# A change to a kernel

A Trainium2 kernel in raw Bass for eight cores. Each change is traced through the code before it is run; then its result is given, and at the end why.

## The inputs

From the reference program:

~~~python
D_MODEL = 1024
BATCH = 1
SEQ = 512
DEPTH = 2
ATT_HEADS = 8
ATT_KV_HEADS = 2
HEAD_DIM = 64
WINDOW = 128
ROT_DIM = HEAD_DIM // 4
ROPE_THETA = 500000.0
SGU_GROUPS = 8
SGU_GROUP_DIM = 64
CHUNK = 128
CONV_WIDTH = 3
CONV_DIM = D_MODEL
D_FF = 2816
PLE_DIM = 256
N_EVEN = (DEPTH + 1) // 2
N_ODD = DEPTH // 2
ALPHA = (2 * DEPTH) ** 0.25
BETA = (8 * DEPTH) ** -0.25
LN_EPS = 1e-5
Q_W = ATT_HEADS * HEAD_DIM
KV_W = ATT_KV_HEADS * HEAD_DIM
SGU_W = SGU_GROUPS * SGU_GROUP_DIM
AB_IN = Q_W + 2 * KV_W + 2 * SGU_W
AB_OUT = Q_W + SGU_W
kernel_name = "hybrid_gmlp_swa_shortconv_deepnorm"
_drawn_inputs = setup_inputs
def setup_inputs(seed: int = 0) -> dict:
    key = jax.random.key(seed)
    ks = jax.random.split(key, 24)
    nrm = jax.random.normal
    f32 = jnp.float32
    x = nrm(ks[0], (BATCH, SEQ, D_MODEL), f32)
    p = nrm(ks[1], (DEPTH, BATCH, SEQ, PLE_DIM), f32)
    offset = jax.random.randint(ks[2], (BATCH, 1), 0, 4096, dtype=jnp.int32)
    positions = offset + jnp.arange(SEQ, dtype=jnp.int32)[None, :]
    ln_g = 1.0 + 0.02 * nrm(ks[3], (DEPTH, 3, D_MODEL), f32)
    ln_b = 0.02 * nrm(ks[4], (DEPTH, 3, D_MODEL), f32)
    ffn_w_gate = nrm(ks[5], (DEPTH, 2, D_MODEL, D_FF), f32) * D_MODEL ** -0.5
    ffn_w_up = nrm(ks[6], (DEPTH, 2, D_MODEL, D_FF), f32) * D_MODEL ** -0.5
    ffn_w_down = nrm(ks[7], (DEPTH, 2, D_FF, D_MODEL), f32) * (D_FF ** -0.5 * BETA)
    ab_w_in = nrm(ks[8], (N_EVEN, D_MODEL, AB_IN), f32) * D_MODEL ** -0.5
    ab_sinks = nrm(ks[9], (N_EVEN, ATT_HEADS), f32)
    sgu_ln_g = 1.0 + 0.02 * nrm(ks[10], (N_EVEN, SGU_W), f32)
    sgu_ln_b = 0.02 * nrm(ks[11], (N_EVEN, SGU_W), f32)
    sgu_w_s = nrm(ks[12], (N_EVEN, SGU_GROUPS, CHUNK, CHUNK), f32) * CHUNK ** -0.5
    sgu_b_s = 1.0 + 0.1 * nrm(ks[13], (N_EVEN, SGU_GROUPS, CHUNK), f32)
    ab_w_out = nrm(ks[14], (N_EVEN, AB_OUT, D_MODEL), f32) * (AB_OUT ** -0.5 * BETA)
    sc_w_in = nrm(ks[15], (N_ODD, D_MODEL, 3 * CONV_DIM), f32) * D_MODEL ** -0.5
    sc_conv_w = nrm(ks[16], (N_ODD, CONV_WIDTH, CONV_DIM), f32) * CONV_WIDTH ** -0.5
    sc_w_out = nrm(ks[17], (N_ODD, CONV_DIM, D_MODEL), f32) * (CONV_DIM ** -0.5 * BETA)
    ple_w_proj = nrm(ks[18], (DEPTH, PLE_DIM, D_MODEL), f32) * PLE_DIM ** -0.5
    ple_w_gate = nrm(ks[19], (DEPTH, D_MODEL, D_MODEL), f32) * D_MODEL ** -0.5
    return {"x": x, "p": p, "positions": positions, "ln_g": ln_g, "ln_b": ln_b,
            "ffn_w_gate": ffn_w_gate, "ffn_w_up": ffn_w_up, "ffn_w_down": ffn_w_down,
            "ab_w_in": ab_w_in, "ab_sinks": ab_sinks, "sgu_ln_g": sgu_ln_g, "sgu_ln_b": sgu_ln_b,
            "sgu_w_s": sgu_w_s, "sgu_b_s": sgu_b_s, "ab_w_out": ab_w_out,
            "sc_w_in": sc_w_in, "sc_conv_w": sc_conv_w, "sc_w_out": sc_w_out,
            "ple_w_proj": ple_w_proj, "ple_w_gate": ple_w_gate}
def setup_inputs(seed=0):
    import zlib
    import numpy as np
    out = dict(_drawn_inputs(seed))
    spreads = {}
    factors = {'ab_sinks': 8.0, 'sgu_ln_g': 8.0, 'sgu_ln_b': 8.0, 'sgu_b_s': 3.789}
    for name, (base, spread) in spreads.items():
        noise = np.random.default_rng([zlib.crc32(name.encode()), seed]).standard_normal(out[name].shape)
        drawn = base * np.exp(spread * noise) if base else spread * noise
        out[name] = __import__('jax').numpy.asarray(drawn.astype(out[name].dtype))
    for name, factor in factors.items():
        out[name] = (out[name] * factor).astype(out[name].dtype)
    return out
~~~

## The kernel

This version passes the check below. Parts that the changes do not touch are left out, as marked.

~~~python
from contextlib import ExitStack
import concourse.bass as bass
import numpy as np
from concourse import mybir
F32 = mybir.dt.float32
F32R = mybir.dt.float32r
I32 = mybir.dt.int32
ALU = mybir.AluOpType
ACT = mybir.ActivationFunctionType
AX = mybir.AxisListType
P = 128
CORES = 8
SEQ = 512
OWN = SEQ // CORES
HALO = 2
MAIN = OWN + HALO
EARLY = 128
WIN = EARLY + MAIN
D = 1024
# ... lines 20 to 25 stand in the diff
FT = D_FF // P
FJOBS = FT // 2
SLAB = 2048
RAW = 12
GROWN = 3
# ... lines 31 to 33 left out
PLE_T = 256 // P
HEADS, KV, HEAD_DIM = 8, 2, 64
QT = HEADS * HEAD_DIM // P
GROUPS, GROUP_DIM = 8, 64
CHUNK = WINDOW = 128
ROT, ROT_HALF = 16, 8
# ... lines 40 to 46 left out
    first, n = {}, 0
    for layer in range(DEPTH):
        for half in range(2):
# ... lines 50 to 58 left out
        for name, count in (("ple_proj", 1), ("ple_gate", 4)):
# ... lines 60 to 63 left out
    slot, after, load = [], [], []
# ... lines 65 to 80 left out
    scale = 2.0 ** (11 - np.floor(np.log2(rest)))
    c2 = float(np.floor(rest * scale) / scale)
    return c1, c2, float(TWO_PI - c1 - c2)
def build_program(nc, weights, xT, pT, positions, ln_gb, sinks, sgu_gb, sgu_wT, sgu_b, conv_w,
                  consts, att_mask, sgu_mask, starts, outT):
    FIRST, N_SLABS = plan_slabs()
# ... lines 87 to 89 left out
    with ctx:
        def sb(name, shape, dt=F32):
            return ctx.enter_context(nc.sbuf_tensor(name, shape, dt))
        def sem(name):
            return ctx.enter_context(nc.semaphore(name))
# ... lines 95 to 109 left out
        x_hi, x_lo = x_parts[:, :, 0, :], x_parts[:, :, 1, :]
        first_size, main_size = padded(4 * FT * WIN), padded(4 * FT * MAIN)
        at = place("inner_space", max(2 * first_size, 2 * main_size + 4 * GROWN * SLAB) // 4)
# ... lines 113 to 124 left out
        normed = {"E": nc.alloc_sbuf_tensor_at("normed_E", [P, D], F32, offset=normed_at), "M": sb("normed_M", [P, D])}
        low_rows = nc.alloc_sbuf_tensor_at("low_rows", [P, QUADS, HALF], F32R, offset=normed_at)
        stats6 = {g: sb(f"stats6_{g}", [P, 2, 6]) for g in "EM"}
        stats2 = {g: sb(f"stats2_{g}", [P, 2]) for g in "EM"}
        dev = {g: sb(f"dev_{g}", [P, 2]) for g in "EM"}
        shift = {g: sb(f"shift_{g}", [P, 1]) for g in "EM"}
# ... lines 131 to 137 left out
        gb = sb("gb", [P, 2, 3 * DEPTH, DT])
        p_raw = sb("p_raw", [P, DEPTH * PLE_T * MAIN])
        p_hi, p_lo = sb("p_hi", [P, DEPTH * PLE_T * MAIN], F32R), sb("p_lo", [P, DEPTH * PLE_T * MAIN], F32R)
        nsink = sb("nsink", [P, HEADS])
        amask = sb("amask", [P, WIN])
        spatial = {g: sb(f"spatial_{g}", [P, GROUPS, MAIN]) for g in "EM"}
# ... lines 144 to 156 left out
        vz = {g: sb(f"vz_{g}", [P, KV, P]) for g in "EM"}
# ... lines 158 to 168 left out
        ple_s, ple_t = conv_c, conv_cz
        bank = [ctx.enter_context(nc.psum_tensor(f"bank{b}", [P, 512], F32)) for b in range(8)]
        loaded = [sem(f"loaded{s}") for s in range(RAW + GROWN)]
        hi_ready, lo_ready, slab_used = sem("hi_ready"), sem("lo_ready"), sem("slab_used")
# ... lines 173 to 182 left out
        xT_ready = {g: [sem(f"xT_ready_{g}{h}") for h in range(QUADS)] for g in "EM"}
        x_hi_ready = {g: [sem(f"x_hi_ready_{g}{h}") for h in range(QUADS)] for g in "EM"}
        x_lo_ready = {g: [sem(f"x_lo_ready_{g}{h}") for h in range(QUADS)] for g in "EM"}
# ... lines 186 to 190 left out
        low_copied = sem("low_copied")
# ... lines 192 to 198 stand in the diff
        k_rotated, q_rotated, k_turned, q_turned = (sem(n) for n in ("k_rotated", "q_rotated", "k_turned", "q_turned"))
# ... lines 200 to 213 left out
        gate_copied, gate_whole = sem("gate_copied"), sem("gate_whole")
        sig_ready, ple_ready, ple_turned = sem("sig_ready"), sem("ple_ready"), sem("ple_turned")
        TOK = {"E": EARLY, "M": MAIN, "O": OWN}
        AT = {"E": 0, "M": EARLY, "O": EARLY + HALO}
        WIDE_BANKS = ((0, 1), (2, 3))
# ... lines 219 to 227 stand in the diff
        PT_BANKS, PV_BANK, MIX_BANK, SGUT_BANK = {"E": (0, 2), "M": (4, 6)}, 0, 1, 2
        AHEAD = 2
# ... lines 230 to 236 stand in the diff
            return "EM" if (layer, half) == (0, 0) else "M"
        def x_banks(layer, half):
# ... lines 239 to 246 stand in the diff
        def quad(buf, h, g):
            return buf[:, h * PER:(h + 1) * PER, AT[g]:AT[g] + TOK[g]]
        def high_cols(g):
            return slice(AT[g], AT[g] + TOK[g]) if g != "O" else slice(0, OWN)
        def x_high(k, g):
            return x_hi[:, k, high_cols(g)]
        def x_low(k, g):
            return x_lo[:, k, high_cols(g)] if g != "O" else x_hi[:, k, OWN:2 * OWN]
        def inner_quad(buf, h):
            return buf[:, h * PER:(h + 1) * PER, :]
        def first_parts(k, g):
            return cols(first_o_hi, k, g), cols(first_o_lo, k, g)
        def main_parts(k, g):
# ... lines 260 to 265 stand in the diff
            k, src = slice(2 * j, 2 * j + 2), tiles(TURN_BANK, 2, MAIN)
# ... lines 267 to 311 left out
            nc.gpsimd.tensor_tensor(sv["E"][:, :], sv["E"][:, :], sgu_gain[:, 0:HALF], ALU.mult).then_inc(v_chain, 1)
            pool.wait_ge(v_chain, 1)
            nc.gpsimd.tensor_tensor(sv["E"][:, :], sv["E"][:, :], sgu_gain[:, HALF:2 * HALF], ALU.add).then_inc(v_normed_E, 1)
        @block.scalar
        def _(act):
            done, warmed = [0], [0]
            def split_to(last):
                for n in range(done[0], min(last + 1, N_SLABS)):
                    act.wait_ge(loaded[SLOT[n]], 16 * SLOT_LOAD[n])
                    if n >= RING:
                        act.wait_ge(slab_used, n - RING + 1)
                    nc.scalar.activation(w_hi[:, n % RING, :], raw[SLOT[n]][:, :], ACT.Copy).then_inc(hi_ready, 1)
                    done[0] = n + 1
            def warm(func):
                nc.scalar.activation(warm_tile[:, warmed[0]:warmed[0] + 1], eps[:, 0:1], func)
                warmed[0] += 1
# ... lines 328 to 377 left out
            def ffn(layer, half):
                n0, count = FIRST["up", layer, half], FJOBS * (2 * layer + half - 1)
                def inner_high(j):
                    act.wait_ge(inner_turned, count + j + 1)
                    dst, _, src = inner_places(layer, half, j)
                    nc.scalar.activation(dst, src, ACT.Copy).then_inc(inner_hi, 1)
                for j in range(FJOBS):
                    last = n0 + 2 * j + 1
                    split_to(last + 2)
                    act.wait_ge(slab_used, last + 1)
                    if j >= 2:
                        act.wait_ge(inner_ready, count + j - 1)
                    nc.scalar.activation(gate[0:MAIN, j % 2, :], bank[UP_BANK[j % 2]][0:MAIN, 0:256],
                                         ACT.Silu).then_inc(silu_ready, 1)
                    if j > 0:
                        inner_high(j - 1)
                split_to(FIRST["down", layer, half] + 4)
                inner_high(FJOBS - 1)
                split_to(FIRST["down", layer, half] + 8)
                warm(ACT.Sqrt)
            def packed_ffn(layer, half):
# ... lines 399 to 408 left out
                def inner_high(j):
                    act.wait_ge(inner_turned, count + j + 1)
                    dst, _, src = inner_places(layer, half, j)
# ... lines 412 to 424 left out
                warm(ACT.Sqrt)
            def deviation(g, i):
# ... lines 427 to 473 stand in the diff
                for i, g in enumerate("ME"):
                    split_to(sv_first + i)
                    act.wait_ge(*((main_kv_done, 1) if g == "M" else (slab_used, kv + 1)))
                    for head in range(KV):
                        c = slice(head * HEAD_DIM, (head + 1) * HEAD_DIM)
                        nc.scalar.activation(vz[g][0:TOK[g], head, c], bank[KV_BANKS[g]][0:TOK[g], P + c.start:P + c.stop],
                                             ACT.Copy).then_inc(vz_ready, 1)
                split_to(su_rest)
                act.wait_ge(q_turned, 1)
                nc.scalar.activation(qT[:, :, :], tiles(QT_BANK, QT, MAIN), ACT.Copy).then_inc(qT_ready, 1)
# ... lines 484 to 558 left out
            def embedding(layer):
                n0, n, packed = FIRST["ple_gate", layer], TOK[PLE_GROUP[layer]], PLE_GROUP[layer] == "O"
                for h in range(QUADS):
# ... lines 562 to 570 stand in the diff
                    warm(ACT.Silu)
# ... lines 572 to 581 left out
        def _(dve):
            done, chain = [0], [0]
            def link(ins):
                chain[0] += 1
                ins.then_inc(dve_chain, 1)
                dve.wait_ge(dve_chain, chain[0])
            def split_to(last):
                for n in range(done[0], min(last + 1, N_SLABS)):
                    dve.wait_ge(hi_ready, n + 1)
                    s = n % RING
                    nc.vector.tensor_tensor(w_lo[SLOT[n]][:, :], raw[SLOT[n]][:, :], w_hi[:, s, :].bitcast(F32),
                                            ALU.subtract).then_inc(lo_ready, 1)
                    done[0] = n + 1
            def low(dst, whole, high, signal):
                nc.vector.tensor_tensor(dst, whole, high.bitcast(F32), ALU.subtract).then_inc(signal, 1)
# ... lines 597 to 662 left out
            def ffn(layer, half):
                n0, count = FIRST["up", layer, half], FJOBS * (2 * layer + half - 1)
                def inner_low(j):
                    dve.wait_ge(inner_hi, count + j + 1)
                    high, dst, src = inner_places(layer, half, j)
                    low(dst, src, high, inner_lo)
                for j in range(FJOBS):
                    split_to(n0 + 2 * j + 3)
                    if j >= 2:
                        dve.wait_ge(inner_turned, count + j - 1)
                    dve.wait_ge(silu_ready, count + j + 1)
                    nc.vector.scalar_tensor_tensor(out=inner[0:MAIN, j % 2, :], in0=gate[0:MAIN, j % 2, :],
                                                   scalar=FFN_SCALE, in1=bank[UP_BANK[j % 2]][0:MAIN, 256:512],
                                                   op0=ALU.mult, op1=ALU.mult).then_inc(inner_ready, 1)
                    if j > 0:
                        inner_low(j - 1)
                split_to(FIRST["down", layer, half] + 4)
                inner_low(FJOBS - 1)
            def packed_ffn(layer, half):
                n0, count = FIRST["up", layer, half], FJOBS * (2 * layer + half - 1)
                def product(j):
                    if j >= 2:
                        dve.wait_ge(inner_turned, count + j - 1)
                    dve.wait_ge(silu_ready, count + j + 1)
                    nc.vector.scalar_tensor_tensor(out=inner[0:OWN, j % 2, :], in0=gate[0:OWN, j % 2, :],
                                                   scalar=FFN_SCALE, in1=bank[PACKED_UP_BANK[j % 3]][0:OWN, 256:512],
                                                   op0=ALU.mult, op1=ALU.mult).then_inc(inner_ready, 1)
                def inner_low(j):
                    dve.wait_ge(inner_hi, count + j + 1)
                    high, dst, src = inner_places(layer, half, j)
                    low(dst, src, high, inner_lo)
                for j in range(FJOBS + 1):
                    split_to(n0 + 2 * j + 3)
                    if j > 0:
                        product(j - 1)
                    split_to(n0 + 2 * j + 4)
                    if j > 1:
                        inner_low(j - 2)
                split_to(FIRST["down", layer, half] + 4)
                inner_low(FJOBS - 1)
            def statistics(g, parts):
                for i, part in parts:
                    ins = nc.vector.bn_stats(stats6[g][0:TOK[g], i, :], part)
                return ins
            def aggregate(g, parts, signal):
                n = TOK[g]
                nc.vector.bn_aggr(stats2[g][0:n, :], stats6[g][0:n, 0:parts, :]).then_inc(signal, 1)
# ... lines 710 to 715 stand in the diff
                return buf[:, 2 * p:2 * p + 2, AT[g]:AT[g] + TOK[g]]
            def split_half(h, r):
                steps = HALF_STEPS[h]
                dve.wait_ge(xT_ready["M"][h], steps * r)
                nc.vector.tensor_copy(quad(x_hi, h, "M"), quad(x, h, "M")).then_inc(x_hi_ready["M"][h], steps)
                dve.wait_ge(x_hi_ready["M"][h], steps * r)
                nc.vector.tensor_tensor(quad(x_lo, h, "M"), quad(x, h, "M"), quad(x_hi, h, "M").bitcast(F32),
                                        ALU.subtract).then_inc(x_lo_ready["M"][h], steps)
            def sum_statistics(g, banks, h):
# ... lines 725 to 733 stand in the diff
                        link(nc.vector.tensor_tensor(sums(g, banks, h), bank[banks[g][h]][0:OWN, :],
# ... lines 735 to 737 left out
                    else:
                        dve.wait_ge(*((main_summed, 1) if first else (slab_used, last + 1)))
                whole_sums(0)
                sum_statistics(g, banks, 0)
                whole_sums(1)
# ... lines 743 to 778 stand in the diff
                    link(sum_statistics("E", banks, 1))
                    aggregate("E", QUADS, var_ready["E"])
                    dve.wait_ge(std_ready["E"], 1)
                    scale_and_shift("E", shift_ready["E"])
                    split_to(last + 4)
# ... lines 784 to 790 stand in the diff
                c, sn = (t[0:n, "EM".index(g), :].unsqueeze(1).broadcast_to([n, heads, ROT]) for t in (cos, sin))
# ... lines 792 to 796 left out
                ins = nc.vector.tensor_tensor(d[:, :, 0:ROT], d[:, :, 0:ROT], t, ALU.add)
                ins.then_inc(signal, 1)
# ... lines 799 to 843 left out
                    nc.vector.tensor_copy(probsT["M"][0:m, g, :],
                                          bank[PT_BANKS["M"][g]][0:m, 0:QT * MAIN]).then_inc(probsT_M, 1)
# ... lines 846 to 909 left out
            def embedding(layer):
                n0, r, g = FIRST["ple_gate", layer], X_OF["ple", layer], PLE_GROUP[layer]
                n = TOK[g]
                for h in range(QUADS):
                    c = slice(h * HALF, (h + 1) * HALF)
                    split_to(n0 + 3 + h)
                    dve.wait_ge(sig_ready, QUADS * layer + h + 1)
# ... lines 917 to 923 stand in the diff
            for layer in range(DEPTH):
# ... lines 925 to 932 left out
        def _(pe):
            def three_passes(out, a_hi, a_lo, n, c, start, stop):
# ... lines 935 to 958 stand in the diff
                for g in groups:
# ... lines 960 to 982 left out
            def two_passes(out, packed, high, n, c, start, stop):
# ... lines 984 to 988 left out
                    last = product()
# ... lines 990 to 1006 stand in the diff
                nc.tensor.matmul(bank[b][0:OWN, :], ident_r[:, OWN:2 * OWN], low_rows[:, i, :],
                                 start=False, stop=True,
                                 skip_group_check=True).then_inc(signal, 1)
# ... lines 1010 to 1022 left out
            def turn(out, src, n, width=P):
                return nc.tensor.transpose(out, src, ident[0:n, 0:n])
# ... lines 1025 to 1033 left out
            def first_down():
# ... lines 1035 to 1043 left out
                    out_slab(n0 + d, d, slabs, banks, "M", first_parts, main_summed if d == slabs - 1 else None)
# ... lines 1045 to 1051 stand in the diff
                    nc.tensor.matmul(bank[IDLE_BANK][:, 0:WIN], kz[:, 0, 0:P], kz[:, 1, :], start=True, stop=True)
                for f in range(FT):
# ... lines 1054 to 1057 left out
                    for i, b in enumerate(WIDE_BANKS[f % 2]):
                        for k in range(DT):
# ... lines 1060 to 1070 left out
                            last = nc.tensor.matmul(bank[b][:, 0:WIN], w_lo[SLOT[f]][:, c], x_hi[:, k, :],
# ... lines 1072 to 1078 stand in the diff
                    if j >= 1:
                        pe.wait_ge(inner_lo, count + j)
                    for kk in range(2):
                        last = turn(bank[TURN_BANK][:, kk * MAIN:(kk + 1) * MAIN],
                                    inner[0:MAIN, j % 2, kk * P:(kk + 1) * P], MAIN)
                    last.then_inc(inner_turned, 1)
# ... lines 1085 to 1095 stand in the diff
                    add_low_rows(PACKED_UP_BANK[j % 3], 0, up_whole)
                def turn_inner(j):
                    pe.wait_ge(inner_ready, count + j + 1)
                    if j >= 1:
                        pe.wait_ge(inner_lo, count + j)
# ... lines 1101 to 1103 left out
                    last.then_inc(inner_turned, 1)
# ... lines 1105 to 1111 stand in the diff
                        turn_inner(j - 2)
                    packed_x_slab(n0 + 2 * j + 1, 1, PACKED_UP_BANK[j % 3], refresh if j == 0 else None)
                for d in range(FT // 2):
                    pe.wait_ge(inner_lo, count + d + 1)
# ... lines 1116 to 1121 left out
                        turn_inner(FJOBS - 1)
# ... lines 1123 to 1146 stand in the diff
                x_slab(sv_first, 0, SV_BANKS, "E")
# ... lines 1148 to 1153 left out
                turn(bank[KT_BANK][:, EARLY:WIN], kq["kM"][0:m, :], m).then_inc(k_turned, 1)
                x_slab(sv_first, 0, SV_BANKS, "M").then_inc(slab_used, 1)
# ... lines 1156 to 1204 left out
            def conv_mixer():
# ... lines 1206 to 1212 left out
                def turn_b(h):
                    pe.wait_ge(b_ready, h + 1)
                    for k in range(PER):
# ... lines 1216 to 1222 stand in the diff
                x_job(n0 + 6, {"M": 4})
                x_job(n0 + 8, {"M": 5}, between=lambda: turn_cz(1))
                x_job(n0 + 10, {"M": 6}, between=lambda: turn_b(0))
                for d in range(4):
                    if d % 2 == 0:
                        pe.wait_ge(conv_lo, d // 2 + 1)
                    packed_slab(out + d, d, 4, OUT_BANKS[1])
# ... lines 1230 to 1246 stand in the diff
                def turn_added(h):
# ... lines 1248 to 1269 stand in the diff
                    first_ffn()
                    attention_mixer()
                else:
                    ffn(layer, 0, X_OF["ple", 0])
                    norm(layer, 0)
# ... lines 1275 to 1285 stand in the diff
    return first, max(first, 0), OWN * (core + 1)
def masks_of(core):
    first, _, _ = window(core)
# ... lines 1289 to 1305 left out
    def jobs(w, width=HALF):
# ... lines 1307 to 1315 left out
    for layer in range(DEPTH):
        for half in range(2):
# ... lines 1318 to 1343 left out
        first, begin, end = window(core)
        at = begin - first
# ... lines 1346 to 1353 left out
        bias = np.zeros((MAIN, GROUPS), np.float32)
# ... lines 1355 to 1376 left out
~~~

## The check

Each version is built for the chip and then run in the instruction-level simulator with its race detector on. The run must end, and the outputs must be finite and agree with the reference within bounds. A version can fail by a data race, a semaphore race, a deadlock, NaN or inf, wrong values, a read of memory that it has not written, or a refusal by the build. The simulator fills memory that was never written with NaN and refuses most reads of bytes that still belong to an earlier tile. The race detector takes semaphore waits and drains, with what follows from them, as order. Queue order serves between TensorE's matmuls and transposes, except in the row-tile case below; on another engine it does not order a compute instruction's write after an earlier compute instruction's read, whatever the distance. It also counts as data races, when nothing orders them, two engines on one PSUM bank and 32-partition quadrant, reads included; two matmuls from different row tiles of one tiling mode into one bank and quadrant; and two Pool instructions in which different Q7 cores both read or both write the same 16 partitions, the cores being counted from each operand's start partition. A wait on an engine's compute instruction covers its earlier compute instructions. Most reads of SBUF or PSUM bytes last written under another tensor's name are refused, padding included.

## Change 1, to the kernel above

~~~diff
--- before.py
+++ after.py
@@ -20,6 +20,7 @@
 DT = D // P
 HALF = 512
 QUADS = 2
+PIECES, QUARTER = 4, 256
 PER = DT // QUADS
 DEPTH = 2
 D_FF = 2816
@@ -192,7 +193,7 @@
         var_ready = {g: sem(f"var_ready_{g}") for g in "EM"}
         std_ready = {g: sem(f"std_ready_{g}") for g in "EM"}
         shift_ready = {g: sem(f"shift_ready_{g}") for g in "EM"}
-        normed_ready = {g: [sem(f"normed_ready_{g}{h}") for h in range(QUADS)] for g in "EM"}
+        normed_ready = {g: [sem(f"normed_ready_{g}{q}") for q in range(PIECES)] for g in "EM"}
         x_turned = {g: sem(f"x_turned_{g}") for g in "EM"}
         for by_group in (xT_ready, x_hi_ready, x_lo_ready, var_ready, std_ready, shift_ready, normed_ready, x_turned):
             by_group["O"] = by_group["M"]
@@ -219,9 +220,9 @@
         UP_BANK, TURN_BANK = (0, 1), 7
         PACKED_UP_BANK = (0, 1, 2)
         FIRST_DOWN_BANKS, DOWN_BANKS = {"E": (4, 5), "M": (6, 7)}, {"M": (1, 3), "O": (3, 5)}
-        FIRST_X_BANKS, X_BANKS = {"E": (0, 1), "M": (2, 3)}, {"M": (7, 2), "O": (7, 2)}
+        FIRST_X_BANKS, X_BANKS = {"E": (0, 1), "M": (2, 0, 3)}, {"M": (7, 6, 2), "O": (7, 6, 2)}
         OUT_BANKS = ((3, 5), (3, 4))
-        PLE_BANKS, GATE_BANKS = ((4, 5), (4, 1)), (0, 6)
+        PLE_BANKS, GATE_BANKS, ADDED_BANKS = ((4, 5), (4, 1)), ((0, 1), (0, 3)), (7, 2)
         PLE_GROUP = ("M", "O")
         Q_BANK, SU_BANK, KV_BANKS, SV_BANKS = 6, 7, {"E": 4, "M": 2}, {"E": 5, "M": 3}
         KT_BANK, QT_BANK, SCORE_BANK = 1, 0, (0, 2, 4, 6)
@@ -230,7 +231,7 @@
         X_OF = {(0, 0): 1, (0, 1): 2, (0, 2): 3, ("ple", 0): 4, (1, 0): 5, (1, 1): 6, (1, 2): 7,
                 ("ple", 1): 8}
         PACKED, PACKED_FFN = ((1, 1), (1, 2)), (1, 1)
-        HALF_STEPS = (2, 1)
+        HALF_STEPS = (4, 2)
         FFN_SCALE = 0.5 / ALPHA
         MIX_SCALE = 1.0 / ALPHA
         def groups_of(layer, half):
@@ -239,8 +240,8 @@
             return FIRST_X_BANKS if (layer, half) == (0, 0) else X_BANKS
         def down_banks(layer, half):
             return FIRST_DOWN_BANKS if (layer, half) == (0, 0) else DOWN_BANKS
-        IDLE_BANK, AFTER_TURN, WARM_START = 6, 14, 26
-        BEFORE_TURN = {(0, 1): 22, (0, 2): 0, (1, 0): 22, (1, 1): 38, (1, 2): 20}
+        IDLE_BANK, BETWEEN_TURNS, AFTER_TURN, WARM_START = 0, 4, 3, 26
+        BEFORE_TURN = {(0, 1): 15, (0, 2): 0, (1, 0): 15, (1, 1): 26, (1, 2): 4}
         PIECE = SLAB // HEAD
         def cols(buf, k, g):
             return buf[:, k, AT[g]:AT[g] + TOK[g]]
@@ -260,6 +261,12 @@
             return o_hi[:, k, :], o_lo[:, k, :]
         def tiles(b, n, width, at=0):
             return bank[b][:, at:at + n * width].rearrange("p (k t) -> p k t", k=n)
+        def x_tile(banks, d, n):
+            if d < 2:
+                return bank[banks[0]][:, d * n:(d + 1) * n]
+            if d < PER:
+                return bank[banks[1]][:, (d - 2) * n:(d - 1) * n]
+            return bank[banks[2]][:, (d - PER) * n:(d - PER + 1) * n]
         def sums(g, banks, h):
             return whole[0:OWN, h * HALF:(h + 1) * HALF] if g == "O" else bank[banks[g][h]][0:TOK[g], :]
         def inner_places(layer, half, j):
@@ -427,47 +434,60 @@
                 act.wait_ge(var_ready[g], i + 1)
                 nc.scalar.activation(dev[g][0:TOK[g], 0:1], stats2[g][0:TOK[g], 1:2], ACT.Sqrt,
                                      bias=eps[0:TOK[g], 1:2]).then_inc(std_ready[g], 1)
-            def normalise(g, i, h, banks):
-                n = TOK[g]
+            def normalise(g, i, q, size, banks, signal):
+                n, h = TOK[g], q * QUARTER // HALF
+                at = q * QUARTER % HALF
                 act.wait_ge(shift_ready[g], i + 1)
-                nc.scalar.activation(normed[g][0:n, h * HALF:(h + 1) * HALF], sums(g, banks, h), ACT.Identity,
-                                     scale=dev[g][0:n, 1:2], bias=shift[g][0:n, :]).then_inc(normed_ready[g][h], 1)
-            def refresh(g, i, h, r, banks):
-                act.wait_ge(x_turned[g], (0 if g == "E" else QUADS * i) + h + 1)
-                src = tiles(banks[g][h], PER, TOK[g])
+                nc.scalar.activation(normed[g][0:n, q * QUARTER:q * QUARTER + size], sums(g, banks, h)[:, at:at + size],
+                                     ACT.Identity, scale=dev[g][0:n, 1:2], bias=shift[g][0:n, :]).then_inc(signal, 1)
+            def scale_tile(dst, src, i, d):
+                return nc.scalar.activation(dst, src, ACT.Identity, scale=gb[:, 0, i, d:d + 1], bias=gb[:, 1, i, d:d + 1])
+            def refresh_early(h, banks):
+                act.wait_ge(x_turned["E"], h + 1)
+                src = tiles(banks["E"][h], PER, EARLY)
                 for k in range(PER):
                     d = h * PER + k
-                    ins = nc.scalar.activation(cols(x, d, g), src[:, k, :], ACT.Identity,
-                                               scale=gb[:, 0, i, d:d + 1], bias=gb[:, 1, i, d:d + 1])
-                ins.then_inc(xT_ready[g][h], 1)
-                act.wait_ge(xT_ready[g][h], r)
-                nc.scalar.activation(x_high(slice(h * PER, (h + 1) * PER), g), quad(x, h, g), ACT.Copy).then_inc(x_hi_ready[g][h], 1)
+                    ins = scale_tile(cols(x, d, "E"), src[:, k, :], 0, d)
+                ins.then_inc(xT_ready["E"][h], 1)
+                act.wait_ge(xT_ready["E"][h], 1)
+                nc.scalar.activation(quad(x_hi, h, "E"), quad(x, h, "E"), ACT.Copy).then_inc(x_hi_ready["E"][h], 1)
             def norm(layer, which, last, banks, next_func):
-                i, r = 3 * layer + which, X_OF[layer, which]
+                i, r, first = 3 * layer + which, X_OF[layer, which], (layer, which) == (0, 0)
                 g = "O" if (layer, which) in PACKED else "M"
+                n, src = TOK[g], x_banks(layer, which)[g]
                 split_to(last + 2)
                 if g == "O":
                     for h, (signal, count) in enumerate(((half_summed, i + 1), (slab_used, last + 1))):
                         act.wait_ge(signal, count)
                         nc.scalar.activation(fold[0:OWN, h * HALF:(h + 1) * HALF], bank[banks[g][h]][OWN:2 * OWN, :],
                                              ACT.Copy).then_inc(low_copied, 1)
+                elif not first:
+                    split_to(last + 3)
                 deviation(g, i)
-                normalise(g, i, 1, banks)
-                if (layer, which) != (0, 0):
-                    split_to(last + 3)
-                refresh(g, i, 1, r, x_banks(layer, which))
-                if next_func is not None:
-                    split_to(last + 4)
-                    warm(next_func)
-                if (layer, which) == (0, 0):
+                for q in (1, 2, 3):
+                    normalise(g, i, q, QUARTER, banks, normed_ready[g][q])
+                for p in range(2):
+                    act.wait_ge(x_turned[g], PIECES * i + 3 + p)
+                    for d in (PER + 2 * p, PER + 2 * p + 1):
+                        ins = scale_tile(cols(x, d, g), x_tile(src, d, n), i, d)
+                    ins.then_inc(xT_ready[g][1], 1)
+                    act.wait_ge(xT_ready[g][1], 2 * r - 1 + p)
+                    k = slice(PER + 2 * p, PER + 2 * p + 2)
+                    nc.scalar.activation(x_high(k, g), x[:, k, AT[g]:AT[g] + n], ACT.Copy).then_inc(x_hi_ready[g][1], 1)
+                if first:
                     split_to(last + 3)
                     deviation("E", i)
                     act.wait_ge(spatial_ready, 2)
                     for h in range(QUADS):
-                        normalise("E", i, h, banks)
+                        normalise("E", i, 2 * h, HALF, banks, normed_ready["E"][h])
                     split_to(last + 4)
                     for h in range(QUADS):
-                        refresh("E", i, h, r, x_banks(layer, which))
+                        refresh_early(h, FIRST_X_BANKS)
+                else:
+                    split_to(last + 3)
+                    if next_func is not None:
+                        warm(next_func)
+                    split_to(last + 4)
             def attention_mixer():
                 kv, sv_first, su_rest, out = (FIRST[n, 0] for n in ("kv", "sv", "su_rest", "mix_out"))
                 act.wait_ge(setup_ready, 5)
@@ -562,9 +582,9 @@
                     split_to(n0 + 2 * h + 3)
                     act.wait_ge(slab_used, n0 + 2 * h + 2)
                     if packed:
-                        nc.scalar.activation(low_rows[:, h, :], bank[GATE_BANKS[h]][:, :], ACT.Copy).then_inc(gate_copied, 1)
+                        nc.scalar.activation(low_rows[:, h, :], bank[GATE_BANKS[layer][h]][:, :], ACT.Copy).then_inc(gate_copied, 1)
                         act.wait_ge(gate_whole, h + 1)
-                    nc.scalar.activation(ple_s[0:n, h * HALF:(h + 1) * HALF], bank[GATE_BANKS[h]][0:n, :],
+                    nc.scalar.activation(ple_s[0:n, h * HALF:(h + 1) * HALF], bank[GATE_BANKS[layer][h]][0:n, :],
                                          ACT.Sigmoid).then_inc(sig_ready, 1)
                 if layer < DEPTH - 1:
                     split_to(n0 + 6)
@@ -710,6 +730,9 @@
             def scale_and_shift(g, signal):
                 n = TOK[g]
                 link(nc.vector.reciprocal(dev[g][0:n, 1:2], dev[g][0:n, 0:1]))
+                shift_of(g, signal)
+            def shift_of(g, signal):
+                n = TOK[g]
                 nc.vector.scalar_tensor_tensor(out=shift[g][0:n, :], in0=stats2[g][0:n, 0:1], scalar=-1.0,
                                                in1=dev[g][0:n, 1:2], op0=ALU.mult, op1=ALU.mult).then_inc(signal, 1)
             def pair(buf, p, g):
@@ -725,9 +748,9 @@
                 return statistics(g, [(h, sums(g, banks, h))])
             def norm(layer, which, last, banks):
                 i, r, first = 3 * layer + which, X_OF[layer, which], (layer, which) == (0, 0)
-                split_to(last + (2 if (layer, which) == (0, 2) or first else 1))
                 g = "O" if (layer, which) in PACKED else "M"
                 n = TOK[g]
+                split_to(last + (1 if g == "O" else 2))
                 def whole_sums(h):
                     if g == "O":
                         dve.wait_ge(low_copied, QUADS * PACKED.index((layer, which)) + h + 1)
@@ -743,36 +766,26 @@
                 link(sum_statistics(g, banks, 1))
                 aggregate(g, QUADS, var_ready[g])
                 dve.wait_ge(std_ready[g], i + 1)
-                scale_and_shift(g, shift_ready[g])
-                nc.vector.tensor_scalar(normed[g][0:n, 0:HALF], sums(g, banks, 0), stats2[g][0:n, 0:1],
+                link(nc.vector.reciprocal(dev[g][0:n, 1:2], dev[g][0:n, 0:1]))
+                nc.vector.tensor_scalar(normed[g][0:n, 0:QUARTER], sums(g, banks, 0)[:, 0:QUARTER], stats2[g][0:n, 0:1],
                                         dev[g][0:n, 1:2], ALU.subtract, ALU.mult).then_inc(normed_ready[g][0], 1)
-                if which == 2:
+                shift_of(g, shift_ready[g])
+                src = x_banks(layer, which)[g]
+                for d in range(PER):
+                    if d % 2 == 0:
+                        dve.wait_ge(x_turned[g], PIECES * i + d // 2 + 1)
+                    nc.vector.tensor_scalar(cols(x, d, g), x_tile(src, d, n), gb[:, 0, i, d:d + 1],
+                                            gb[:, 1, i, d:d + 1], ALU.mult, ALU.add).then_inc(xT_ready[g][0], 1)
+                    dve.wait_ge(xT_ready[g][0], 4 * r - 3 + d)
+                    nc.vector.tensor_copy(x_high(d, g), cols(x, d, g)).then_inc(x_hi_ready[g][0], 1)
+                    dve.wait_ge(x_hi_ready[g][0], 4 * r - 3 + d)
+                    low(x_low(d, g), cols(x, d, g), x_high(d, g), x_lo_ready[g][0])
+                if g == "O":
                     split_to(last + 2)
-                dve.wait_ge(x_turned[g], QUADS * i + 1)
-                src = tiles(x_banks(layer, which)[g][0], PER, n)
-                def scale_tile(d):
-                    return nc.vector.tensor_scalar(cols(x, d, g), src[:, d, :], gb[:, 0, i, d:d + 1],
-                                                   gb[:, 1, i, d:d + 1], ALU.mult, ALU.add)
-                def pair_high(p):
-                    dve.wait_ge(xT_ready[g][0], 2 * r - 1 + p)
-                    nc.vector.tensor_copy(x_high(slice(2 * p, 2 * p + 2), g), pair(x, p, g)).then_inc(x_hi_ready[g][0], 1)
-                def pair_low(p):
-                    dve.wait_ge(x_hi_ready[g][0], 2 * r - 1 + p)
-                    k = slice(2 * p, 2 * p + 2)
-                    low(x_low(k, g), pair(x, p, g), x_high(k, g), x_lo_ready[g][0])
-                scale_tile(0)
-                scale_tile(1).then_inc(xT_ready[g][0], 1)
-                scale_tile(2)
-                pair_high(0)
-                scale_tile(3).then_inc(xT_ready[g][0], 1)
-                pair_low(0)
-                pair_high(1)
-                pair_low(1)
-                if not first:
-                    split_to(last + (3 if which == 2 else 2))
-                dve.wait_ge(x_hi_ready[g][1], r)
-                k = slice(PER, DT)
-                low(x_low(k, g), quad(x, 1, g), x_high(k, g), x_lo_ready[g][1])
+                for p in range(2):
+                    k = slice(PER + 2 * p, PER + 2 * p + 2)
+                    dve.wait_ge(x_hi_ready[g][1], 2 * r - 1 + p)
+                    low(x_low(k, g), x[:, k, AT[g]:AT[g] + n], x_high(k, g), x_lo_ready[g][1])
                 if first:
                     dve.wait_ge(slab_used, last + 1)
                     sum_statistics("E", banks, 0)
@@ -784,7 +797,6 @@
                     for h in range(QUADS):
                         dve.wait_ge(x_hi_ready["E"][h], r)
                         low(quad(x_lo, h, "E"), quad(x, h, "E"), quad(x_hi, h, "E"), x_lo_ready["E"][h])
-                split_to(last + 2)
             def rotate(dst, src, g, heads, signal):
                 n = TOK[g]
                 s, d = (t.rearrange("p (h e) -> p h e", h=heads) for t in (src, dst))
@@ -917,7 +929,7 @@
                     nc.vector.tensor_tensor(ple_t[0:n, c], ple_s[0:n, c], bank[PLE_BANKS[layer][h]][0:n, :],
                                             ALU.mult).then_inc(ple_ready, 1)
                     dve.wait_ge(ple_turned, QUADS * layer + h + 1)
-                    nc.vector.tensor_tensor(quad(x, h, g), quad(x, h, g), tiles(X_BANKS[g][h], PER, n),
+                    nc.vector.tensor_tensor(quad(x, h, g), quad(x, h, g), tiles(ADDED_BANKS[h], PER, n),
                                             ALU.add).then_inc(xT_ready["M"][h], HALF_STEPS[h])
                     if layer < DEPTH - 1:
                         split_half(h, r)
@@ -935,24 +947,31 @@
                 nc.tensor.matmul(out, a_hi, w_hi[:, n % RING, c], start=start, stop=False)
                 nc.tensor.matmul(out, a_hi, w_lo[SLOT[n]][:, c], start=False, stop=False)
                 return nc.tensor.matmul(out, a_lo, w_hi[:, n % RING, c], start=False, stop=stop)
-            def x_slab(n, s, banks, g, width=HALF, refresh=None):
+            def wait_for_x(g, k, r):
+                h = k // PER
+                if h == 0 or k % 2 == 0:
+                    count = 4 * r - 3 + k if h == 0 else 2 * r - 1 + (k - PER) // 2
+                    pe.wait_ge(x_hi_ready[g][h], count)
+                    pe.wait_ge(x_lo_ready[g][h], count)
+            def x_slab(n, s, banks, g, width=HALF, refresh=None, late=None):
                 per = SLAB // width
                 pe.wait_ge(lo_ready, n + 1)
                 for kk in range(per):
                     k = s * per + kk
                     h = k // PER
-                    if refresh is not None and g == "M" and h == 0 and k % 2 == 0:
-                        pe.wait_ge(x_hi_ready[g][h], 2 * refresh - 1 + k // 2)
-                        pe.wait_ge(x_lo_ready[g][h], 2 * refresh - 1 + k // 2)
+                    if refresh is not None and g != "E":
+                        wait_for_x(g, k, refresh)
                     elif refresh is not None and k % PER == 0:
                         pe.wait_ge(x_hi_ready[g][h], refresh)
                         pe.wait_ge(x_lo_ready[g][h], refresh)
+                    if late is not None and k == 1:
+                        late()
                     last = three_passes(bank[banks[g]][0:TOK[g], 0:width], cols(x_hi, k, g), cols(x_lo, k, g),
                                         n, slice(kk * width, (kk + 1) * width), k == 0, k == DT - 1)
                 return last
-            def x_job(n, banks, refresh=None, between=None):
+            def x_job(n, banks, refresh=None, between=None, late=None):
                 for s in range(QUADS):
-                    x_slab(n + s, s, banks, "M", HALF, refresh).then_inc(slab_used, 1)
+                    x_slab(n + s, s, banks, "M", HALF, refresh, late if s == 0 else None).then_inc(slab_used, 1)
                     if between is not None and s == 0:
                         between()
             def add_x(banks, groups, start=False):
@@ -990,17 +1009,14 @@
                 return last
             def x_pack(k):
                 return x_parts[:, k, 0, 0:2 * OWN]
-            def packed_x_slab(n, s, b, refresh=None):
+            def packed_x_slab(n, s, b, refresh=None, late=None):
                 pe.wait_ge(lo_ready, n + 1)
                 for kk in range(PER):
                     k = s * PER + kk
-                    h = k // PER
-                    if refresh is not None and h == 0 and k % 2 == 0:
-                        pe.wait_ge(x_hi_ready["O"][h], 2 * refresh - 1 + k // 2)
-                        pe.wait_ge(x_lo_ready["O"][h], 2 * refresh - 1 + k // 2)
-                    elif refresh is not None and k % PER == 0:
-                        pe.wait_ge(x_hi_ready["O"][h], refresh)
-                        pe.wait_ge(x_lo_ready["O"][h], refresh)
+                    if refresh is not None:
+                        wait_for_x("O", k, refresh)
+                    if late is not None and k == 1:
+                        late()
                     last = two_passes(bank[b], x_pack(k), x_parts[:, k, 0, 0:OWN], n, slice(kk * HALF, (kk + 1) * HALF), k == 0, k == DT - 1)
                 last.then_inc(slab_used, 1)
             def add_low_rows(b, i, signal):
@@ -1045,7 +1061,7 @@
                 for d in range(slabs - AHEAD, slabs):
                     out_slab(n0 + d, d, slabs, banks, "E", first_parts)
                     if d == slabs - 2:
-                        turn_x("M", 0, FIRST_X_BANKS)
+                        turn_x("M", 0, FIRST_X_BANKS, range(PIECES))
             def first_ffn():
                 pe.wait_ge(kz_cleared, 1)
                 for _ in range(WARM_START):
@@ -1072,7 +1088,7 @@
                                                     start=False, stop=(k == DT - 1))
                         last.then_inc(slab_used if i else gate_done, 1)
                 first_down()
-            def ffn(layer, half, refresh):
+            def ffn(layer, half, refresh, late=None):
                 n0, count = FIRST["up", layer, half], FJOBS * (2 * layer + half - 1)
                 def turn_inner(j):
                     pe.wait_ge(inner_ready, count + j + 1)
@@ -1085,11 +1101,11 @@
                 for j in range(FJOBS):
                     if j >= 2:
                         pe.wait_ge(inner_ready, count + j - 1)
-                    x_job(n0 + 2 * j, {"M": UP_BANK[j % 2]}, refresh if j == 0 else None)
+                    x_job(n0 + 2 * j, {"M": UP_BANK[j % 2]}, refresh if j == 0 else None, late=late if j == 0 else None)
                     if j > 0:
                         turn_inner(j - 1)
                 down(layer, half, lambda d: pe.wait_ge(inner_lo, count + d + 1), lambda: turn_inner(FJOBS - 1))
-            def packed_ffn(layer, half, refresh):
+            def packed_ffn(layer, half, refresh, late):
                 n0, down0, count = FIRST["up", layer, half], FIRST["down", layer, half], FJOBS * (2 * layer + half - 1)
                 def make_whole(j):
                     pe.wait_ge(up_copied, j + 1)
@@ -1105,7 +1121,8 @@
                 for j in range(FJOBS):
                     if j >= 3:
                         pe.wait_ge(inner_ready, count + j - 2)
-                    packed_x_slab(n0 + 2 * j, 0, PACKED_UP_BANK[j % 3], refresh if j == 0 else None)
+                    packed_x_slab(n0 + 2 * j, 0, PACKED_UP_BANK[j % 3], refresh if j == 0 else None,
+                                  late if j == 0 else None)
                     if j > 0:
                         make_whole(j - 1)
                     if j > 1:
@@ -1123,24 +1140,39 @@
             def keep_warm(products):
                 for _ in range(products):
                     nc.tensor.matmul(bank[IDLE_BANK][:, 0:DEPTH * PLE_T * MAIN], ident_r[:, :], p_hi[:, :], start=True, stop=True)
-            def turn_x(g, i, banks):
-                n = TOK[g]
+            def turn_early():
                 for h in range(QUADS):
-                    pe.wait_ge(normed_ready[g][h], i + 1)
+                    pe.wait_ge(normed_ready["E"][h], 1)
                     for k in range(PER):
                         d = h * PER + k
-                        last = turn(bank[banks[g][h]][:, k * n:(k + 1) * n], normed[g][0:n, d * P:(d + 1) * P], n)
+                        last = turn(bank[FIRST_X_BANKS["E"][h]][:, k * EARLY:(k + 1) * EARLY],
+                                    normed["E"][:, d * P:(d + 1) * P], EARLY)
+                    last.then_inc(x_turned["E"], 1)
+            def turn_x(g, i, banks, pieces):
+                n = TOK[g]
+                for q in pieces:
+                    pe.wait_ge(normed_ready[g][q], i + 1)
+                    for d in (2 * q, 2 * q + 1):
+                        last = turn(x_tile(banks[g], d, n), normed[g][0:n, d * P:(d + 1) * P], n)
                     last.then_inc(x_turned[g], 1)
-            def norm(layer, which):
+            def norm(layer, which, between=None):
+                g, i = "O" if (layer, which) in PACKED else "M", 3 * layer + which
                 pe.wait_ge(p_hi_ready, 1)
                 keep_warm(BEFORE_TURN[layer, which])
-                turn_x("O" if (layer, which) in PACKED else "M", 3 * layer + which, X_BANKS)
+                turn_x(g, i, X_BANKS, (0,))
+                if between is not None:
+                    between()
+                else:
+                    keep_warm(BETWEEN_TURNS)
+                turn_x(g, i, X_BANKS, (1,))
                 keep_warm(AFTER_TURN)
+            def late_turn(layer, which):
+                return lambda: turn_x("O" if (layer, which) in PACKED else "M", 3 * layer + which, X_BANKS, (2, 3))
             def attention_mixer():
                 q, su_first, kv, sv_first, su_rest, out = (FIRST[n, 0] for n in ("q", "su", "kv", "sv", "su_rest", "mix_out"))
                 m, r = MAIN, X_OF[0, 0]
                 x_job(q, {"M": Q_BANK}, r)
-                turn_x("E", 0, FIRST_X_BANKS)
+                turn_early()
                 x_slab(su_first, 0, {"M": SU_BANK}, "M").then_inc(slab_used, 1)
                 x_slab(kv, 0, KV_BANKS, "M", 2 * P).then_inc(main_kv_done, 1)
                 x_slab(kv, 0, KV_BANKS, "E", 2 * P, r).then_inc(slab_used, 1)
@@ -1216,7 +1248,7 @@
                         d = h * PER + k
                         last = turn(bank[(0, 1)[h]][:, k * m:(k + 1) * m], conv_b[0:m, d * P:(d + 1) * P], m)
                     last.then_inc(b_turned, 1)
-                x_job(n0, {"M": 0}, X_OF[1, 0])
+                x_job(n0, {"M": 0}, X_OF[1, 0], late=late_turn(1, 0))
                 x_job(n0 + 2, {"M": 1})
                 x_job(n0 + 4, {"M": 3})
                 turn_cz(0)
@@ -1230,17 +1262,16 @@
                     if d == 0:
                         turn_b(1)
                         add_x({"O": OUT_BANKS[1]}, "O")
-            def embedding_products(layer):
-                n = FIRST["ple_proj", layer]
+            def embedding_products(layer, parts):
+                n, tokens = FIRST["ple_proj", layer], TOK[PLE_GROUP[layer]]
                 pe.wait_ge(lo_ready, n + 1)
                 pe.wait_ge(p_lo_ready, 1)
-                tokens = TOK[PLE_GROUP[layer]]
-                for kk in range(PLE_T):
+                for kk, h in parts:
                     c = slice((layer * PLE_T + kk + 1) * MAIN - tokens, (layer * PLE_T + kk + 1) * MAIN)
-                    for h in range(QUADS):
-                        last = three_passes(bank[PLE_BANKS[layer][h]][0:tokens, :], p_hi[:, c], p_lo[:, c], n,
-                                            slice(kk * D + h * HALF, kk * D + (h + 1) * HALF), kk == 0, kk == PLE_T - 1)
-                last.then_inc(slab_used, 1)
+                    last = three_passes(bank[PLE_BANKS[layer][h]][0:tokens, :], p_hi[:, c], p_lo[:, c], n,
+                                        slice(kk * D + h * HALF, kk * D + (h + 1) * HALF), kk == 0, kk == PLE_T - 1)
+                if (PLE_T - 1, QUADS - 1) in parts:
+                    last.then_inc(slab_used, 1)
             def embedding(layer):
                 n0, g = FIRST["ple_gate", layer], PLE_GROUP[layer]
                 m = TOK[g]
@@ -1248,22 +1279,22 @@
                     pe.wait_ge(ple_ready, QUADS * layer + h + 1)
                     for k in range(PER):
                         d = h * PER + k
-                        last = turn(bank[X_BANKS["M"][h]][:, k * m:(k + 1) * m], ple_t[0:m, d * P:(d + 1) * P], m)
+                        last = turn(bank[ADDED_BANKS[h]][:, k * m:(k + 1) * m], ple_t[0:m, d * P:(d + 1) * P], m)
                     last.then_inc(ple_turned, 1)
                 def make_whole(h):
                     pe.wait_ge(gate_copied, h + 1)
-                    add_low_rows(GATE_BANKS[h], h, gate_whole)
+                    add_low_rows(GATE_BANKS[layer][h], h, gate_whole)
                 if g == "O":
-                    packed_x_slab(n0, 0, GATE_BANKS[0], X_OF[layer, 2])
-                    packed_x_slab(n0 + 1, 1, GATE_BANKS[0], X_OF[layer, 2])
-                    packed_x_slab(n0 + 2, 0, GATE_BANKS[1])
+                    packed_x_slab(n0, 0, GATE_BANKS[layer][0], X_OF[layer, 2], late_turn(layer, 2))
+                    packed_x_slab(n0 + 1, 1, GATE_BANKS[layer][0], X_OF[layer, 2])
+                    packed_x_slab(n0 + 2, 0, GATE_BANKS[layer][1])
                     make_whole(0)
-                    packed_x_slab(n0 + 3, 1, GATE_BANKS[1])
+                    packed_x_slab(n0 + 3, 1, GATE_BANKS[layer][1])
                     turn_added(0)
                     make_whole(1)
                 else:
-                    x_job(n0, {"M": GATE_BANKS[0]}, X_OF[layer, 2])
-                    x_job(n0 + 2, {"M": GATE_BANKS[1]}, between=lambda: turn_added(0))
+                    x_job(n0, {"M": GATE_BANKS[layer][0]}, X_OF[layer, 2], late=late_turn(layer, 2))
+                    x_job(n0 + 2, {"M": GATE_BANKS[layer][1]}, between=lambda: turn_added(0))
                 turn_added(1)
             for layer in range(DEPTH):
                 if layer == 0:
@@ -1275,11 +1306,13 @@
                     conv_mixer()
                 norm(layer, 1)
                 if (layer, 1) == PACKED_FFN:
-                    packed_ffn(layer, 1, X_OF[layer, 1])
+                    packed_ffn(layer, 1, X_OF[layer, 1], late_turn(layer, 1))
+                    embedding_products(layer, ((0, 0), (0, 1), (1, 0), (1, 1)))
+                    norm(layer, 2)
                 else:
-                    ffn(layer, 1, X_OF[layer, 1])
-                embedding_products(layer)
-                norm(layer, 2)
+                    ffn(layer, 1, X_OF[layer, 1], late_turn(layer, 1))
+                    embedding_products(layer, ((0, 0), (1, 0)))
+                    norm(layer, 2, lambda: embedding_products(layer, ((0, 1), (1, 1))))
                 embedding(layer)
 def window(core):
     first = OWN * core - HALO - EARLY
~~~

### Trace

1. Hunks in order.
 - Constants: `PIECES, QUARTER = 4, 256`.
 - `normed_ready` gets four semaphores per group.
 - `FIRST_X_BANKS["M"]` becomes (2, 0, 3) and `X_BANKS` becomes (7, 6, 2). `GATE_BANKS` goes per layer and `ADDED_BANKS` is new.
 - `HALF_STEPS` becomes (4, 2). `IDLE_BANK` goes from 6 to 0, and the warm counts change.
 - `x_tile` maps tile d to a bank and a column.
 - Scalar: `normalise` works by quarters, `norm` takes x tiles 4 to 7 in two pairs, `refresh_early` is new, and `embedding` uses the layer's gate banks.
 - Vector: `shift_of` is split out. `norm` normalises the first quarter and refreshes tiles 0 to 3 singly. The split points move.
 - Tensor: `wait_for_x`, `late`, `turn_early`, `turn_x` by pieces, `between`, and `embedding_products` by parts.

2. Refresh counts. For half 0, the vector loop increments `xT_ready[g][0]`, `x_hi_ready` and `x_lo_ready` once per tile, and waits for `4 * r - 3 + d`. At r=1 these are 1, 2, 3, 4; at r=2 they are 5 to 8. `wait_for_x` uses the same `4 * r - 3 + k`. Half 1 gives two steps per round: `2 * r - 1 + p` is 1, 2 at r=1 and 3, 4 at r=2, and the tensor side asks for `2 * r - 1 + (k - PER) // 2`, i.e. 1 at k=4 and 2 at k=6. The embedding round increments by `HALF_STEPS[h]`, 4 and 2, so r=4 ends at 16 and 8. `ffn(1, 0)` with refresh 4 waits for 13 to 16. The counts agree.

3. `x_tile` widths. With n=66, tiles 0, 1 fill columns 0:132 of the first bank, tiles 2, 3 fill 0:132 of the second, and tiles 4 to 7 fill 0:264 of the third. All fit in 512 fp32 columns. So piece 0 has a bank to itself and piece 1 has one too, while pieces 2 and 3 share `banks[2]`.

4. Bank 0 as the idle bank. Could `keep_warm` overwrite live data? In `norm(0, 2)` the last user is up job 10 in `UP_BANK[0]`, read by the Silu and then by the vector product that increments `inner_ready`. `turn_inner(FJOBS - 1)` waits for that increment before the last down slabs, so bank 0 is free. In `norm(0, 1)` bank 0 held `PV_BANK` and others. The attention readers are in omitted lines, so nothing is concluded from them.

5. First norm, banks (2, 0, 3) against `FIRST_X_BANKS["E"]` = (0, 1). `turn_early` writes bank 0 after `normed_ready["E"][0]`, which needs `shift_ready["E"]`, issued by the vector engine after its reads of tiles 2, 3 from bank 0. Those reads are also followed by waited-on `xT_ready` values. This closes.

6. Gate banks. Layer 0 has (0, 1) beside down sums in (1, 3). The second gate job writes bank 1. The last readers of bank 1 are the vector quarter 0 (signalled by `normed_ready[0]`) and the scalar quarter 1 (`normed_ready[1]`), both waited for by `turn_x` before the gate products. Layer 1 has (0, 3) with sums moved to `whole` in SBUF; bank 3's halves are read before normalising. `ADDED_BANKS` (7, 2) are rewritten only in the second gate job, after the first has waited for all x tiles.

7. `embedding_products` in two parts: bank 4 takes (0,0),(1,0), and bank 5 takes (0,1),(1,1). Each has start at kk=0 and stop at kk=1. `slab_used` is incremented only where (1,1) is present, hence once. The vector wait `(slab_used, last + 1)` precedes the first turn. Does `last` include the projection slab, which is now released after piece 0? The callers of `norm` are left out; old split points (`last + 2`, `last + 3` for `which == 2`, one more than elsewhere) fit `last` being the final down slab, with the projection at last+1. A cycle is not shown.

8. The shared bank of pieces 2 and 3. The tensor side:
`for q in pieces:` / `pe.wait_ge(normed_ready[g][q], i + 1)` / two transposes into `x_tile(banks[g], d, n)` / `last.then_inc(x_turned[g], 1)`.
The scalar side:
`act.wait_ge(x_turned[g], PIECES * i + 3 + p)` then `scale_tile(cols(x, d, g), x_tile(src, d, n), i, d)` for d = 4, 5 at p=0.
At i=0 in the first norm, piece 0 makes the count 1, piece 1 makes it 2, piece 2 makes it 3, and piece 3 makes it 4. At p=0 the scalar engine goes on at 3, when only tiles 4, 5 are in bank 3. Tiles 6, 7 are then written to bank 3, columns 132:264, by piece 3.

9. Is there an edge between the scalar reads of tiles 4, 5 and the tensor writes of tiles 6, 7? Before piece 3 the tensor engine waits only for `normed_ready["M"][3]`. That increment comes from `normalise(g, i, 3, ...)`, which the scalar queue issues before the p loop, so it says nothing about the later reads. In the other direction, the reads at p=0 wait for 3, which covers piece 2 and earlier but not piece 3's transposes. Neither order is enforced.

10. Do they touch the same quadrants? Each transpose writes 128 partitions by 66 columns, and `scale_tile` reads all 128 partitions. Both are in bank 3, all four quadrants. Disjoint columns do not help: the Trainium skill's PSUM page says a TensorE write and a ScalarE read in one bank and quadrant collide even at disjoint columns, and hardware does not arbitrate.

11. Do they meet in practice? The scalar engine has already finished quarter 3 when it reaches the wait for 3, so piece 3's wait is met by the time its reads start. Tensor transposes of tiles 6, 7 follow piece 2 at once while the activation reading tile 4 begins. They overlap naturally.

12. Later trips repeat it. At i=1, `late_turn` calls pieces (2, 3) into bank 2, counts 7 and 8, and the scalar engine reads at 7. `norm(1, 1)` with n=64 does likewise. Pieces 0 and 1 escape because the vector engine reads bank 7 at the first count while piece 1 goes to bank 6.

13. Weighing. Counts, gate banks and the idle bank hold where printed; the slab order rests on omitted callers without a shown cycle. The unordered pair in bank 3 arises in the first norm of layer 0, before any of the later changes is reached, and on every schedule. The forecast is a PSUM bank conflict between the scalar reads of tiles 4, 5 and the tensor transposes of tiles 6, 7.

Verdict before the run: it fails with a data race (chance of passing: 4 in 100).

### Result

The version failed with a data race.

~~~text
PsumBankConflict: PSUM bank conflict (core 0): PE WRITE(bank3) and the earlier Activation READ(bank3) both use PSUM bank 3, partitions 0-31, and nothing orders them: the earlier instruction is Activation instruction #142 and engine PE is only synchronized with Activation instructions through #140.
Prior Instruction I-776 : ACT Activation out=[dt.float32@x_set+1098:[[1552, 128], [1, 66]]] in=[dt.float32@bank3_set+66:[[512, 128], [1, 66]], dt.float32@gb_set+53:[[96, 128], [1, 1]], dt.float32@gb_set+5:[[96, 128], [1, 1]], 0] func=ActivationFunctionType.Identity  update:S[xT_ready_M1]++1
Current Instruction I-3832 :  PE Matmult wait:S[normed_ready_M3]>=1 out=[dt.float32@bank3_set+132:[[512, 128], [1, 66]]] in=[dt.float32@cst_set:[[136, 66], [1, 66]], dt.float32@normed_M_set+768:[[1024, 66], [1, 128]]] start_tensor_calc=True stop_tensor_calc=True is_transpose=True tile_size=(128, 128) tile_position=(0, 0) 
~~~

## Trying a fix

Steps 8 to 10 found it: I-776 reads tile 4 in bank3 columns 66 to 131, and I-3832 writes tile 6 from column 132, waiting only for `normed_ready_M3`. The reads must follow piece 3; waiting for all four pieces serves every norm without another bank.

~~~diff
--- before.py
+++ after.py
@@ -468,5 +468,5 @@
                     normalise(g, i, q, QUARTER, banks, normed_ready[g][q])
                 for p in range(2):
-                    act.wait_ge(x_turned[g], PIECES * i + 3 + p)
+                    act.wait_ge(x_turned[g], PIECES * (i + 1))
                     for d in (PER + 2 * p, PER + 2 * p + 1):
                         ins = scale_tile(cols(x, d, g), x_tile(src, d, n), i, d)
~~~

The first scalar read of the shared bank now waits for count 4, so both transposes of piece 3 precede it; norms using bank 2 get the same order. No cycle is added: `normalise` signals quarters 2 and 3 before this wait, and the tensor engine needs no refreshed tile of half 1 to turn them. The increments are unchanged. The remaining risk is a hidden fault in the new use of banks 0 and 6 or in left-out waits and split points. Chance of passing: 83 in 100.

The patched version passed the check.

By the edited wait piece 3's transposes now precede the scalar reads, and the run reports no conflict between them; the patched version was not run on a chip. It cures the fault and gives up refreshing tiles 4, 5 while tiles 6, 7 are transposed. "I-776 reads tile 4" is false: `x_tile` puts tile 4 at columns 0 to 65, so column 66 starts tile 5. The edited line serves each `norm`; no other place to mend shows.

## Why change 1 failed

The deciding rule comes from the check and the Trainium skill's PSUM page: two engines in one bank and quadrant collide even at disjoint columns. Before the change, `refresh` waited for a count raised only after a half's four tiles were transposed. After it, count 3 releases the scalar reads of tiles 4, 5 while piece 3 still has to write the same bank. That page gives an error and wrong data on trn2 when the two accesses overlap in time, so a run on a chip could go wrong; none is shown here.

The trace in hindsight. The forecast was right, and by the real cause. Steps 8 and 9 decided it, and the message confirms the unordered pair.

Step 11's "has already finished quarter 3" infers completion from issue order, so it rests on a guess; the fault does not need it. Step 6 places every rewrite of `ADDED_BANKS` in the second gate job, which is false: `turn_added(1)` comes after that job, and in layer 1 both calls do. They still follow the waits for all x tiles, so the forecast is not touched. Step 7 guessed `last` from omitted callers, and step 4 left the attention readers of bank 0 open. The patched version keeps both, so its pass rules out a deadlock or a reported conflict there. The message names only the first norm, so it does not confirm step 12's later trips; the same edited wait covers them in the patched version.

To carry over. When a wait for a whole group of PSUM transposes is split into pieces, check whether a later piece still writes the bank that the released reader on another engine uses, and whether anything orders that write against the read. Disjoint columns are no protection within one bank and quadrant.
